# A change to a kernel

A Trainium2 kernel in Tile for eight cores. Each change is traced through the code before it is run; then its result is given, and at the end why.

## The inputs

From the reference program:

~~~python
D_MODEL = 1024
BATCH = 1
SEQ = 1024
DEPTH = 1
MEM_LEN = 256
NORM_EPS = 1e-6
GDN_HEADS = 8
GDN_DK = 128
GDN_DV = 128
GDN_CONV = 4
GDN_CHUNK = 64
DIFF_HEADS = 8
DIFF_DH = 64
DIFF_Q_BLOCK = 128
MEM_HEADS = 4
MEM_DH = 256
N_BRANCH = 3
GDN_W = GDN_HEADS * GDN_DV
GDN_QKV_W = 2 * GDN_HEADS * GDN_DK + GDN_W
DIFF_W = DIFF_HEADS * 2 * DIFF_DH
MEM_W = MEM_HEADS * MEM_DH
IN_SPLITS = (GDN_QKV_W, GDN_HEADS, GDN_HEADS, GDN_W, DIFF_W, DIFF_W, DIFF_W, DIFF_W, MEM_W, MEM_W, N_BRANCH * D_MODEL)
IN_COLS = sum(IN_SPLITS)
kernel_name = "hybrid_gdn_diffattn_memxattn_gated_merge"
_drawn_inputs = setup_float32
def setup_float32(seed: int = 0) -> dict:
    key = jax.random.key(0)
    ks = jax.random.split(key, 20)
    f32 = jnp.float32
    nrm = lambda k, shape, scale: jax.random.normal(k, shape, f32) * scale
    x = nrm(ks[0], (BATCH, SEQ, D_MODEL), 1.0)
    mem = nrm(ks[1], (BATCH, MEM_LEN, D_MODEL), 1.0)
    pre_norm_w = 1.0 + nrm(ks[2], (DEPTH, D_MODEL), 0.02)
    post_norm_w = 1.0 + nrm(ks[3], (DEPTH, D_MODEL), 0.02)
    w_in = nrm(ks[4], (DEPTH, D_MODEL, IN_COLS), D_MODEL ** -0.5)
    gdn_conv_w = nrm(ks[5], (DEPTH, GDN_CONV, GDN_QKV_W), GDN_CONV ** -0.5)
    gdn_a_log = jnp.log(jax.random.uniform(ks[6], (DEPTH, GDN_HEADS), f32, 1.0, 16.0))
    dt = jnp.exp(jax.random.uniform(ks[7], (DEPTH, GDN_HEADS), f32, math.log(1e-3), math.log(1e-1)))
    gdn_dt_bias = dt + jnp.log(-jnp.expm1(-dt))
    gdn_norm_w = 1.0 + nrm(ks[8], (DEPTH, GDN_DV), 0.02)
    diff_lambda = nrm(ks[9], (DEPTH, 4, DIFF_DH), 0.1)
    diff_norm_w = 1.0 + nrm(ks[10], (DEPTH, 2 * DIFF_DH), 0.02)
    mem_norm_w = 1.0 + nrm(ks[11], (DEPTH, D_MODEL), 0.02)
    w_mem_kv = nrm(ks[12], (DEPTH, D_MODEL, 2 * MEM_W), D_MODEL ** -0.5)
    w_br_gdn = nrm(ks[13], (DEPTH, GDN_W, D_MODEL), GDN_W ** -0.5)
    w_br_diff = nrm(ks[14], (DEPTH, DIFF_W, D_MODEL), DIFF_W ** -0.5)
    w_br_mem = nrm(ks[15], (DEPTH, MEM_W, D_MODEL), MEM_W ** -0.5)
    w_out = nrm(ks[16], (DEPTH, D_MODEL, D_MODEL), D_MODEL ** -0.5)
    return {"x": x, "mem": mem, "pre_norm_w": pre_norm_w, "post_norm_w": post_norm_w, "w_in": w_in, "gdn_conv_w": gdn_conv_w, "gdn_a_log": gdn_a_log, "gdn_dt_bias": gdn_dt_bias, "gdn_norm_w": gdn_norm_w, "diff_lambda": diff_lambda, "diff_norm_w": diff_norm_w, "mem_norm_w": mem_norm_w, "w_mem_kv": w_mem_kv, "w_br_gdn": w_br_gdn, "w_br_diff": w_br_diff, "w_br_mem": w_br_mem, "w_out": w_out}
def setup_float32(seed=0):
    import zlib
    import numpy as np
    out = dict(_drawn_inputs(seed))
    spreads = {}
    factors = {'post_norm_w': 4.244,
     'gdn_norm_w': 4.863,
     'diff_lambda': 5.746,
     'diff_norm_w': 5.578,
     'mem_norm_w': 8.0}
    for name, (base, spread) in spreads.items():
        noise = np.random.default_rng([zlib.crc32(name.encode()), seed]).standard_normal(out[name].shape)
        drawn = base * np.exp(spread * noise) if base else spread * noise
        out[name] = __import__('jax').numpy.asarray(drawn.astype(out[name].dtype))
    for name, factor in factors.items():
        out[name] = (out[name] * factor).astype(out[name].dtype)
    return out
def setup_inputs():
    return {k: jnp.asarray(v).astype(jnp.bfloat16) for k, v in setup_float32(0).items()}
~~~

## The kernel

This version passes the check below. Parts that the changes do not touch are left out, as marked.

~~~python
import math
import numpy as np
import ml_dtypes
import concourse.bass as bass
from concourse import mybir
from concourse.libnrt import (
    PhysicalAddress,
    TRN2_NUM_CORES_PER_NODE,
    get_dma_mask_from_physical,
    logical_to_physical_core_id,
)
from concourse.kernels.custom_comms.operand import DstId, remote_transfer
BF = mybir.dt.bfloat16
F32 = mybir.dt.float32
AF = mybir.ActivationFunctionType
ALU = mybir.AluOpType
AX = mybir.AxisListType.X
GROUPS = [list(range(8))]
EPS = 1e-6
def input_shard_spec():
    return {}
def _tables():
    i = np.arange(128)
    cols = [np.eye(128)]
    cols.append(np.where(i[None, :] > i[:, None], -1e30, 0.0))
    cols.append((i[:, None] > i[None, :]).astype(np.float64))
    cols.append((i[None, :] >= i[:, None]).astype(np.float64))
    for b in (2, 4, 8, 16, 32, 64):
        j, n = i[:, None], i[None, :]
        ok = (j // (2 * b) == n // (2 * b)) & (j % (2 * b) < b) & (n % (2 * b) >= b)
        cols.append(-ok.astype(np.float64))
    n, j = i[:, None], i[None, :]
    cols.append(-((j // 2 == n // 2) & (j % 2 == 0) & (n % 2 == 1)).astype(np.float64))
    cb = np.concatenate(cols, axis=1).astype(ml_dtypes.bfloat16)
    u = (i[:, None] <= i[None, :]).astype(np.float32)
# ... lines 36 to 41 left out
    bias[8, :, 0:2] = 1.0
    return cb, u, bias.astype(ml_dtypes.bfloat16)
def kernel(tc, ins, outs):
    nc = tc.nc
    V, S, G, T = nc.vector, nc.scalar, nc.gpsimd, nc.tensor
    SP = nc.sync
    x = ins["x"]
    w_in = ins["w_in"]
    out = outs[0]
    pid = nc.partition_id()
    cb_np, u_np, bias_np = _tables()
    cb_d = nc.inline_tensor(cb_np, name="cb_tab")
    u_d = nc.inline_tensor(u_np, name="u_tab")
    bias_d = nc.inline_tensor(bias_np, name="bias_tab")
    with (
        tc.sbuf_pool(name="wb", bufs=7) as wb,
        tc.sbuf_pool(name="cst", bufs=1) as cst,
        tc.sbuf_pool(name="tp", bufs=12) as tp,
        tc.sbuf_pool(name="f4", bufs=2) as f4p,
        tc.sbuf_pool(name="wk1", bufs=1) as wk1,
        tc.sbuf_pool(name="m4", bufs=2) as m4,
        tc.sbuf_pool(name="up", bufs=3) as up,
        tc.sbuf_pool(name="wk", bufs=2) as wk,
        tc.psum_pool(name="g", bufs=3) as g_pool,
        tc.psum_pool(name="pj", bufs=2) as pj_pool,
        tc.psum_pool(name="sc", bufs=1) as sc_pool,
        tc.psum_pool(name="sm", bufs=1) as sm_pool,
    ):
        def wtile(name):
            return wb.tile([128, 8, 512], BF, name=name, tag="wbig")
        def c2k(name, shape=[128, 8, 128], dt=BF):
            return cst.tile(shape, dt, name=name)
        def t2k(name):
            return tp.tile([128, 8, 128], BF, name=name, tag="t")
        def u2k(name, shape=[128, 8, 128]):
            return up.tile(shape, BF, name=name, tag="u")
        def f4(name, shape=[128, 8, 128], dt=F32):
            return f4p.tile(shape, dt, name=name, tag="f4")
        def pj(name="pjt"):
            return pj_pool.tile([128, 512], F32, name=name, tag="pj")
        def gt(name, shape=[128, 4, 128], dt=F32):
            return g_pool.tile(shape, dt, name=name, tag="g")
        def sct(name):
            return sc_pool.tile([128, 1024], F32, name=name, tag="sc")
        def smt(name, shape=[128, 8, 128]):
            return sm_pool.tile(shape, BF, name=name, tag="sm")
        def small(name, n=8, dt=F32):
            return cst.tile([128, n], dt, name=name)
        f2 = lambda t: t[:].rearrange("p a b -> p (a b)")
        flat = lambda ap: ap.rearrange("p a b -> p (a b)")
        flip = [0]
        def evac(o, i):
            flip[0] ^= 1
            if flip[0]:
                S.copy(o, i)
            else:
                V.tensor_copy(o, i)
        cb = cst.tile([128, 11, 128], BF, name="cb")
        ident, causal, strictL, upI = cb[:, 0, :], cb[:, 1, :], cb[:, 2, :], cb[:, 3, :]
        one_t = cst.tile([128, 1], BF, name="one_t")
        V.memset(one_t[:], 1.0)
        ones = one_t[:, 0:1]
        onesb = ones.to_broadcast([128, 128])
        lvl = {l: cb[:, 3 + l, :] for l in range(1, 7)}
        neg1 = cb[:, 10, :]
        xts = [wb.tile([128, 4, 1024], BF, name=f"xt{a}", tag="wbig") for a in range(2)]
        hT = cst.tile([128, 8, 1024], BF, name="hT")
        xr = x[0].rearrange("(t p) d -> p t d", p=128)
        wT3 = wb.tile([128, 3, 8, 128], BF, name="wT3", tag="wbig")
        wDK = wb.tile([128, 2, 8, 128], BF, name="wDK", tag="wbig")
        wR = wb.tile([128, 8, 384], BF, name="wR", tag="wbig")
        wTn = lambda n_: wT3[:, n_, :, :] if n_ < 3 else wDK[:, n_ - 3, :, :]
        prowA = cst.tile([8, 128], BF, name="prowA")
        prowB = cst.tile([12, 128], BF, name="prowB")
        prowC = cst.tile([10, 128], BF, name="prowC")
# ... lines 117 to 121 left out
        wab = cst.tile([128, 8, 16], BF, name="wab")
        u32 = cst.tile([128, 128], F32, name="u32")
        lamb = cst.tile([128, 2, 2, 64], BF, name="lamb")
        def load_x(a):
            SP.dma_start(xts[a // 2][:, 2 * (a % 2) : 2 * (a % 2) + 2, :], xr[:, 2 * a : 2 * a + 2, :])
        def load_w(dst, base, mult, width, eng=SP):
            eng.dma_start(
                dst,
                w_in[0, :, bass.ds(pid * mult + base, width)].rearrange("(k p) c -> p k c", p=128),
            )
        load_x(0)
        SP.dma_start(cb[:, 0, :], cb_d[:, 0:128])
        SP.dma_start(prowA[:], ins["pre_norm_w"][0].rearrange("(k p) -> k p", p=128))
        load_x(1)
        load_w(wTn(1), 1024, 128, 128)
        load_x(2)
        load_x(3)
        for n_ in range(3):
            SP.dma_start(
                prowB[4 * n_ : 4 * n_ + 4, :], ins["gdn_conv_w"][0, :, bass.ds(pid * 128 + 1024 * n_, 128)]
            )
        load_w(wTn(0), 0, 128, 128)
        load_w(wTn(2), 2048, 128, 128)
        SP.dma_start(wab[:], w_in[0, :, 3072:3088].rearrange("(k p) c -> p k c", p=128))
        SP.dma_start(adb[:, 0:1], ins["gdn_a_log"][0, bass.ds(pid, 1)].partition_broadcast(128))
        SP.dma_start(adb[:, 1:2], ins["gdn_dt_bias"][0, bass.ds(pid, 1)].partition_broadcast(128))
        SP.dma_start(u32[:], u_d[:, :])
        SP.dma_start(cb[:, 1:11, :], cb_d[:, 128:1408].rearrange("p (a b) -> p a b", b=128))
        load_w(wTn(3), 4112, 128, 128)
        load_w(wTn(4), 5136, 128, 128)
        load_w(wR[:, :, 0:128], 3088, 128, 128)
        load_w(wR[:, :, 128:256], 7184, 128, 128)
        load_w(wR[:, :, 256:384], 6160, 128, 128)
        SP.dma_start(prowC[0:8, :], ins["mem_norm_w"][0].rearrange("(k p) -> k p", p=128))
        SP.dma_start(prowC[8:9, :], ins["gdn_norm_w"][0].unsqueeze(0))
        SP.dma_start(prowC[9:10, :], ins["diff_norm_w"][0].unsqueeze(0))
        SP.dma_start(lamb[:], ins["diff_lambda"][0].rearrange("(a b) d -> a b d", a=2).partition_broadcast(128))
        kA = c2k("kA")
        qA = c2k("qA")
        kB = c2k("kB")
        qB = c2k("qB")
        bsl = bias_d[bass.ds(pid, 1), 0, :, :].rearrange("a r s -> (a r) s")
        SP.dma_start(f2(kA)[64:128, :], bsl)
        SP.dma_start(f2(kB)[0:64, :], bsl)
        SP.dma_start(f2(qA)[64:128, :], bias_d[8, 1, :, :])
        SP.dma_start(f2(qB)[0:64, :], bias_d[8, 1, :, :])
        memt = m4.tile([128, 2, 1024], BF, name="memt", tag="m4")
        SP.dma_start(memt[:], ins["mem"][0].rearrange("(t p) d -> p t d", p=128))
        hid = pid // 2
        par = pid % 2
        wkv = wtile("wkv")
        wkvd = ins["w_mem_kv"][0].rearrange("(k p) c -> p k c", p=128)
        SP.dma_start(wkv[:, :, 0:256], wkvd[:, :, bass.ds(hid * 256, 256)])
        SP.dma_start(wkv[:, :, 256:512], wkvd[:, :, bass.ds(hid * 256 + 1024, 256)])
        wmq = wtile("wmq")
        wir = w_in[0].rearrange("(k p) c -> p k c", p=128)
        SP.dma_start(wmq[:, :, 0:256], wir[:, :, bass.ds(hid * 256 + 8208, 256)])
        SP.dma_start(wmq[:, :, 256:512], wir[:, :, bass.ds(hid * 256 + 9232, 256)])
        mhalf = small("mhalf", 8)
        V.memset(mhalf[:], -0.5)
        def rsqrt(dst, src, n):
            G.tensor_tensor(dst, src, mhalf[:, 0:n], ALU.pow)
        rcv = {key: c2k(f"rcv_{key}") for key in ("gdn", "diff", "mem")}
        oT_gdn = c2k("oT_gdn")
        y = c2k("y")
        fo = c2k("fo")
        oT_diff = c2k("oT_diff")
        Zt = {1: rcv["gdn"], 2: oT_gdn, 3: y, 4: fo, 5: oT_diff}
        def columns(dst, rows, n):
            pt = smt("ptc", [128, 128])
            T.transpose(pt[:, 0:n], rows[:], ident[0:n, 0:n])
            V.tensor_copy(dst[:], pt[:, 0:n])
# ... lines 194 to 197 left out
        Rb = cst.tile([128, 1024], BF, name="Rb")
        pre = []
        for n_ in range(3):
            p_ = tp.tile([128, 1028], BF, name=f"pre{n_}", tag="t")
            V.memset(p_[:, 0:4], 0.0)
            pre.append(p_)
        def rows(pr):
            return xts[pr // 2][:, 2 * (pr % 2) : 2 * (pr % 2) + 2, :]
        def square(pr, st):
            if st:
                junk = wk.tile([128, 1024], BF, name="junkd", tag="pd")
            else:
                junk = wk1.tile([128, 1024], BF, name="junk", tag="junk")
            xv = rows(pr)[:, st, :]
            c = 2 * pr + st
            if st:
                V.scalar_tensor_tensor(junk[:], xv, 1.0, xv, ALU.mult, ALU.mult, accum_out=ss[:, c : c + 1])
            else:
                S.activation(junk[:], xv, AF.Square, accum_out=ss[:, c : c + 1])
        def turn(pr):
            pts = []
            for kh in range(2):
                pt = gt("pt", [128, 4, 256], BF)
                for kk_ in range(4):
                    k = 4 * kh + kk_
                    for st in range(2):
                        T.transpose(
                            pt[:, kk_, st * 128 : st * 128 + 128], rows(pr)[:, st, k * 128 : (k + 1) * 128], ident
                        )
                pts.append(pt)
            return pts
        def turned(pr, pts):
            cols = slice(pr * 256, pr * 256 + 256)
            V.tensor_tensor(
                hT[:, 0:4, cols], pts[0][:], prew[:, 0:4].unsqueeze(2).to_broadcast([128, 4, 256]), ALU.mult
            )
            for kk_ in range(4):
                S.activation(hT[:, 4 + kk_, cols], pts[1][:, kk_, :], AF.Copy, scale=prew[:, 4 + kk_ : 5 + kk_])
        def rstd(hf):
            sl = slice(4 * hf, 4 * hf + 4)
            V.tensor_scalar(m2[:, sl], ss[:, sl], 1.0 / 1024, EPS, ALU.mult, ALU.add)
            rsqrt(rs[:, sl], m2[:, sl], 4)
        def spread(hf):
            dg = wk.tile([128, 4, 128], BF, name="dg", tag="dg")
            for st in range(4):
                V.tensor_scalar(dg[:, st, :], ident, rs[:, 4 * hf + st : 4 * hf + st + 1], None, ALU.mult)
            rp = sct("rp")
            T.matmul(rp[:, 0:512], onesb, flat(dg[:]), start=True, stop=True)
            S.copy(Rb[:, hf * 512 : hf * 512 + 512], rp[:, 0:512])
        def project(n_, half, ps, ks):
            for k in ks:
                T.matmul(ps[:], wTn(n_)[:, k, :], hT[:, k, half * 512 : half * 512 + 512], start=k == 0, stop=k == 7)
        def projected(n_, half, ps):
            V.tensor_tensor(
                pre[n_][:, 4 + half * 512 : 4 + half * 512 + 512], ps[:], Rb[:, half * 512 : half * 512 + 512], ALU.mult
            )
        s2k = t2k("s2k")
# ... lines 255 to 260 left out
        A = t2k("A")
        X = t2k("X")
        XT = t2k("XT")
# ... lines 264 to 267 left out
        def silu2(dst, ps):
            th = wk.tile([128, 512], BF, name="cth", tag="cth")
            S.activation(th[:], ps, AF.Tanh, scale=0.5)
            V.scalar_tensor_tensor(dst, th[:], 1.0, ps, ALU.add, ALU.mult)
        def conv_rows(n_, hf, dst):
            cps = gt("cps")
            for c in range(4):
                o = 1 + (4 * hf + c) * 128
                for t in range(4):
                    T.matmul(cps[:, c, :], pre[n_][:, o + t : o + t + 128], diag[:, 4 * n_ + t, :], start=t == 0, stop=t == 3)
            silu2(flat(dst[:, 4 * hf : 4 * hf + 4, :]), flat(cps[:]))
        bc4 = lambda ap: ap.unsqueeze(2).to_broadcast([128, 4, 128])
        halves = [(hf, slice(4 * hf, 4 * hf + 4)) for hf in range(2)]
        def norm_k(hf):
            cs = slice(4 * hf, 4 * hf + 4)
            V.tensor_tensor(sq[:, cs, :], s2k[:, cs, :], s2k[:, cs, :], ALU.mult)
            V.tensor_reduce(ssq[:, cs], sq[:, cs, :], AX, ALU.add)
            V.tensor_scalar(rr[:, cs], ssq[:, cs], 4 * EPS, None, ALU.add)
            rsqrt(rr[:, cs], rr[:, cs], 4)
        def scaled_k(hf):
            for c in range(4 * hf, 4 * hf + 4):
                V.tensor_scalar(kn[:, c, :], s2k[:, c, :], rr[:, c : c + 1], None, ALU.mult)
        EG = t2k("EG")
# ... lines 291 to 294 left out
        E = t2k("E")
        EL = t2k("EL")
        EU = t2k("EU")
        def spread_g(hf):
            Gb = gt("Gb")
            for c in range(4):
                T.matmul(Gb[:, c, :], g[:, 4 * hf + c : 4 * hf + c + 1].to_broadcast([128, 128]), u32[:], start=True, stop=True)
            return Gb
        def decay(hf, Gb):
            cs = slice(4 * hf, 4 * hf + 4)
            V.tensor_tensor(aD[:, cs, :], Gb[:], Gc[:, cs].unsqueeze(2).to_broadcast([128, 4, 128]), ALU.subtract)
            V.tensor_tensor(kdl[:, cs], Gb[:, :, 127], Gc[:, cs], ALU.subtract)
            S.activation(EG[:, cs, :], Gb[:], AF.Exp)
            S.activation(gl[:, cs], Gb[:, :, 127], AF.Exp)
            V.scalar_tensor_tensor(flat(aD[:, cs, :]), flat(aD[:, cs, :]), -1.0, flat(aD[:, cs, :]), ALU.mult, ALU.max)
            S.activation(E[:, cs, :], aD[:, cs, :], AF.Exp, scale=-1.0)
            G.tensor_tensor(EL[:, cs, :], E[:, cs, :], strictL.unsqueeze(1).to_broadcast([128, 4, 128]), ALU.mult)
        def turn_k(hf, cs):
            pt = gt("pt2", [128, 4, 128], BF)
            for c in range(4):
                T.transpose(pt[:, c, :], kn[:, 4 * hf + c, :], ident)
            S.copy(kT[:, cs, :], pt[:])
        def pair_k(hf, cs):
            kk = gt("kk")
            for c in range(4):
                T.matmul(kk[:, c, :], kT[:, 4 * hf + c, :], kT[:, 4 * hf + c, :], start=True, stop=True)
            for c in range(4):
                ci = 4 * hf + c
                V.scalar_tensor_tensor(A[:, ci, :], kk[:, c, :], beta[:, ci : ci + 1], EL[:, ci, :], ALU.mult, ALU.mult)
            V.tensor_tensor(X[:, cs, :], A[:, cs, :], neg1.unsqueeze(1).to_broadcast([128, 4, 128]), ALU.mult)
            V.tensor_tensor(X[:, cs, :], X[:, cs, :], ident.unsqueeze(1).to_broadcast([128, 4, 128]), ALU.add)
        def turn_x(hf, cs):
            pt = gt("pt3", [128, 4, 128], BF)
            for c in range(4):
                T.transpose(pt[:, c, :], X[:, 4 * hf + c, :], ident)
            return S.copy(XT[:, cs, :], pt[:])
        ET = mybir.EngineType
# ... lines 332 to 369 left out
        diag = cst.tile([128, 12, 128], BF, name="diag")
        for n_ in (1, 0, 2):
# ... lines 372 to 379 left out
        ab = cst.tile([128, 8, 2], F32, name="ab")
        am, aab, ex, thb, ln = small("am"), small("aab"), small("ex"), small("thb"), small("ln")
        sp, g, beta, bq = small("sp"), small("g"), small("beta"), small("bq")
        eal, Gc, eG, be = small("eal", 1), small("Gc"), small("eG"), small("be")
# ... lines 384 to 441 left out
        def scale_k(hf):
            cs = slice(4 * hf, 4 * hf + 4)
            G.tensor_tensor(vbk[:, cs, 128:256], kn[:, cs, :], bc4(be[:, cs]), ALU.mult)
            G.tensor_tensor(kd[:, cs, :], kn[:, cs, :], bc4(kds[:, cs]), ALU.mult)
            G.tensor_tensor(dgl[:, cs, :], ident.unsqueeze(1).to_broadcast([128, 4, 128]), bc4(gl[:, cs]), ALU.mult)
        def do_v(hf):
            cs = slice(4 * hf, 4 * hf + 4)
            conv_rows(2, hf, s2v)
            G.tensor_tensor(vbk[:, cs, 0:128], s2v[:, cs, :], bc4(bq[:, cs]), ALU.mult)
        def do_q(hf):
            cs = slice(4 * hf, 4 * hf + 4)
            ps = gt("qps")
            for t in range(4):
                T.matmul(flat(ps[:]), diag[:, t, :], pre[0][:, 1 + hf * 512 + t : 1 + hf * 512 + t + 512], start=t == 0, stop=t == 3)
            silu2(flat(qT[:, cs, :]), flat(ps[:]))
            G.tensor_tensor(sqq[:, cs, :], qT[:, cs, :], qT[:, cs, :], ALU.mult)
            G.tensor_tensor(qdT[:, cs, :], qT[:, cs, :], EG[:, cs, :], ALU.mult)
        def do_aq(hf):
            cs = slice(4 * hf, 4 * hf + 4)
            kq = gt("kq")
            for c in range(4):
                T.matmul(kq[:, c, :], kT[:, 4 * hf + c, :], qT[:, 4 * hf + c, :], start=True, stop=True)
            V.tensor_tensor(AqT[:, cs, :], kq[:], EU[:, cs, :], ALU.mult)
            qn2 = gt("qn2")
            for c in range(4):
                T.matmul(qn2[:, 0, c : c + 1], sqq[:, 4 * hf + c, :], ones, start=True, stop=True)
            V.tensor_scalar(wq[:, cs], qn2[:, 0, 0:4], 128.0 * EPS, 4.0 * EPS * 128.0 * EPS, ALU.mult, ALU.add)
        with tc.issue_after(pool_mark.ins):
            scale_k(0)
            scale_k(1)
        between = {1: (do_v, 0), 2: (do_v, 1), 3: (do_q, 0), 4: (do_q, 1), 5: (do_aq, 0), 6: (do_aq, 1)}
        def colsel(ap, b, part):
            return ap.rearrange("p (m t b) -> p m t b", t=2, b=b)[:, :, part, :]
        def colsel4(ap, b, part):
            return ap.rearrange("p c (m t b) -> p c m t b", t=2, b=b)[:, :, :, part, :]
        for l in range(1, 7):
            b = 2**l
            m = 64 // b
            packed = lambda ap: ap.rearrange("p c (m b) -> p c m b", b=b)
            packed1 = lambda ap: ap.rearrange("p (m b) -> p m b", b=b)
            msk = colsel(lvl[l], b, 1).unsqueeze(1).to_broadcast([128, 4, m, b])
            Z = Zt[l] if l < 6 else t2k("Z6")
            for hf, cs in halves:
# ... lines 485 to 505 left out
        MT = t2k("MT")
        PT = t2k("PT")
# ... lines 508 to 514 left out
        for hf in range(2):
            cs = slice(4 * hf, 4 * hf + 4)
            mp = gt("mp")
            for c in range(4):
# ... lines 519 to 530 left out
        def step(c):
            ps = gt("sps")
            T.matmul(ps[:, 0, :], kd[:, c, :], uw[:, c, 0:128], start=True, stop=False)
            T.matmul(ps[:, 0, :], MT[:, c, :], St[:, c, :], start=False, stop=True)
            V.tensor_copy(St[:, c + 1, :], ps[:, 0, :])
        N = TRN2_NUM_CORES_PER_NODE
        phys = [[logical_to_physical_core_id(lg, nd, trn_type="TRN2") for lg in range(N)] for nd in range(4)]
        def a2a(src, name):
            dst = rcv[name]
            with tc.collective(replica_groups=GROUPS, shared_outs=[dst[:]], sems=1, stream=name) as cc:
                (recv,) = cc.sems
                for arm in tc.SwitchCoreId([mybir.EngineType.Pool], n=4 * N):
                    lg = arm.logical
                    me = lg % 8
                    table = phys[arm.node_id_4]
                    peers = []
                    for r in range(8):
                        to = table[lg - me + r]
                        mask = get_dma_mask_from_physical(int(arm) % N, to)
                        peers.append((bin(mask).count("1"), r, to, mask))
                    taken = 0
                    transfers = []
                    for _, r, to, mask in sorted(peers):
                        free = [e for e in range(16) if (mask & ~taken) >> e & 1][:2]
                        assert len(free) == 2
                        mine = sum(1 << e for e in free)
                        taken |= mine
                        pa = PhysicalAddress.from_phys(to)
                        transfers.append(
                            remote_transfer(
                                dst_ids=[DstId(rid=pa.rid, pnc=pa.pnc)],
                                dma_engine_mask=mine,
                                remote_sem=recv.sem,
                                src=src[:, r, :],
                                dst=dst[:, me, :],
                            )
                        )
                    cc.remote_dma_fused(transfers)
                cc.wait_inc(recv, 16, acquire=[dst[:]])
        for n_, (da, db, sc_) in ((3, (qA, qB, 0.125)), (4, (kA, kB, 1.0))):
            for half in range(2):
                ps = pj()
                for k in range(8):
                    T.matmul(ps[:], wTn(n_)[:, k, :], hT[:, k, half * 512 : half * 512 + 512], start=k == 0, stop=k == 7)
                hs_ = slice(half * 512, half * 512 + 512)
                V.scalar_tensor_tensor(f2(da)[0:64, hs_], ps[0:64, :], sc_, Rb[0:64, hs_], ALU.mult, ALU.mult)
                V.scalar_tensor_tensor(f2(db)[64:128, hs_], ps[64:128, :], sc_, Rb[64:128, hs_], ALU.mult, ALU.mult)
        zz = cst.tile([128, 8, 256], BF, name="zz")
        zs, dzs = zz[:, :, 0:128], zz[:, :, 128:256]
        vd = c2k("vd")
        for st2 in range(2):
            ps = pj()
            for s4 in range(4):
                st = 4 * st2 + s4
                for k in range(8):
                    T.matmul(ps[:, s4 * 128 : s4 * 128 + 128], hT[:, k, st * 128 : (st + 1) * 128], wR[:, k, 256:384], start=k == 0, stop=k == 7)
            for s4 in range(4):
                st = 4 * st2 + s4
                S.mul(vd[:, st, :], ps[:, s4 * 128 : s4 * 128 + 128], rs[:, st : st + 1])
        hsel = cst.tile([128, 8, 512], BF, name="hsel")
        with tc.high_priority(offset=-4000):
            with tc.issue_after(pool_mark.ins):
                for k in range(8):
                    G.tensor_tensor(
                        hsel[:, k, :].rearrange("p (r j) -> p r j", r=8),
                        hT[:, k, :].rearrange("p (r j) -> p r j", r=8)[:, :, bass.ds(par * 64, 64)],
                        Rb[:].rearrange("p (r j) -> p r j", r=8)[:, :, bass.ds(par * 64, 64)],
                        ALU.mult,
                    )
            ms = small("ms", 2)
            dgm = wk.tile([128, 4, 128], BF, name="dgm", tag="dg")
            for st in range(2):
                junk = wk1.tile([128, 1024], BF, name="junk", tag="junk")
                with tc.issue_after(act_mark.ins):
                    S.activation(junk[:], memt[:, st, :], AF.Square, accum_out=ms[:, st : st + 1])
            V.tensor_scalar(ms[:], ms[:], 1.0 / 1024, EPS, ALU.mult, ALU.add)
# ... lines 607 to 609 left out
            mT = m4.tile([128, 8, 256], BF, name="mT", tag="m4")
            for k2 in range(4):
                pt = pj("ptm")
                for kk_ in range(2):
                    k = 2 * k2 + kk_
                    for st in range(2):
                        T.matmul(pt[:, kk_ * 256 + st * 128 : kk_ * 256 + st * 128 + 128], memt[:, st, k * 128 : (k + 1) * 128], dgm[:, st, :], start=True, stop=True)
                for kk_ in range(2):
                    k = 2 * k2 + kk_
                    S.activation(mT[:, k, :], pt[:, kk_ * 256 : kk_ * 256 + 256], AF.Copy, scale=mnw[:, k : k + 1])
            mkT = cst.tile([128, 2, 256], BF, name="mkT")
            mv = cst.tile([128, 2, 256], BF, name="mv")
            for d in range(2):
                ps = pj()
                for k in range(8):
                    T.matmul(ps[:, 0:256], wkv[:, k, d * 128 : d * 128 + 128], mT[:, k, :], start=k == 0, stop=k == 7)
                S.copy(mkT[:, d, :], ps[:, 0:256])
                ps = pj()
                for k in range(8):
                    T.matmul(ps[:, 0:256], mT[:, k, d * 128 : d * 128 + 128], wkv[:, k, 256:512], start=k == 0, stop=k == 7)
                S.copy(mv[:, d, :], ps[:, 0:256])
            mqT = u2k("mqT", [128, 2, 512])
            mzs = u2k("mzs", [128, 2, 512])
            for d in range(4):
                ps = pj()
                for k in range(8):
                    T.matmul(ps[:], wmq[:, k, d * 128 : d * 128 + 128], hsel[:, k, :], start=k == 0, stop=k == 7)
                if d < 2:
                    S.mul(mqT[:, d, :], ps[:], 1.0 / 16)
                else:
                    th = wk.tile([128, 512], BF, name="mth", tag="mth")
                    S.activation(th[:], ps[:], AF.Tanh, scale=0.5)
                    V.scalar_tensor_tensor(mzs[:, d - 2, :], th[:], 1.0, ps[:], ALU.add, ALU.mult)
        hown = c2k("hown")
        def wload(src, name):
            r = []
            for hh in range(2):
                t = wtile(f"{name}{hh}")
                SP.dma_start(t[:], src[:, :, hh * 512 : hh * 512 + 512])
                r.append(t)
            return r
        wg = [wload(wir[:, :, 10256 + 1024 * b : 10256 + 1024 * (b + 1)], f"wg{b}") for b in range(3)]
        wbr = {
            key: wload(ins[f"w_br_{key}"][0].rearrange("(k p) c -> p k c", p=128), f"wbr_{key}")
            for key in ("mem", "gdn", "diff")
        }
        wo = wload(ins["w_out"][0].rearrange("(k p) c -> p k c", p=128), "wo")
        pw = cst.tile([128, 1024], BF, name="pw")
        SP.dma_start(pw[:], ins["post_norm_w"][0].partition_broadcast(128))
        lp = cst.tile([128, 2, 64], F32, name="lp")
        V.tensor_tensor(lp[:], lamb[:, :, 0, :], lamb[:, :, 1, :], ALU.mult)
        ls = small("ls", 2)
        V.tensor_reduce(ls[:], lp[:], AX, ALU.add)
        le = small("le", 2)
        S.activation(le[:], ls[:], AF.Exp)
        nlam = small("nlam", 1)
        V.tensor_tensor(nlam[:], le[:, 1:2], le[:, 0:1], ALU.subtract)
        lam_init = 0.8 - 0.6 * math.exp(-0.3 * 0)
        V.tensor_scalar(nlam[:], nlam[:], -lam_init, None, ALU.add)
        od = c2k("od")
        sums = cst.tile([128, 2, 8], F32, name="sums")
        hd = small("hd")
        for i in range(8):
            nk = (i + 1) * 128
            mx = wk.tile([128, 2], F32, name="mx", tag="mx")
            ps_ = []
            def scores(dst, qq, kk_):
                for c0 in range(0, nk, 512):
                    c1 = min(nk, c0 + 512)
                    last = c1 == nk
                    T.matmul(dst[:, c0:c1], qq[:, i, :], f2(kk_)[:, c0:c1], start=True, stop=not last)
                    if last:
                        T.matmul(dst[:, nk - 128 : nk], ident, causal, start=False, stop=True)
            if i < 4:
                sc = sct("sc")
                scores(sc[:, 0:512], qA, kA)
                scores(sc[:, 512:1024], qB, kB)
                V.tensor_reduce(mx[:], sc[:].rearrange("p (m n) -> p m n", m=2)[:, :, 0:nk], AX, ALU.max, negate=True)
            for m, (qq, kk_) in enumerate(((qA, kA), (qB, kB))):
# ... lines 689 to 695 left out
                p_ = wk.tile([128, 1024], BF, name=f"p{m}", tag=f"p{m}")
                S.activation(p_[:, 0:nk], scv, AF.Exp, bias=mx[:, m : m + 1], accum_out=sums[:, m, i : i + 1])
                ps_.append(p_)
            cf = wk.tile([128, 1], F32, name="cf", tag="cf")
            rc = wk.tile([128, 1], F32, name="rc", tag="rc")
            V.reciprocal(rc[:], sums[:, 1, i : i + 1])
            V.tensor_scalar(cf[:], rc[:], sums[:, 0, i : i + 1], nlam[:, 0:1], ALU.mult, ALU.mult)
            pd = wk.tile([128, 1024], BF, name="pd", tag="pd")
            V.scalar_tensor_tensor(pd[:, 0:nk], ps_[1][:, 0:nk], cf[:, 0:1], ps_[0][:, 0:nk], ALU.mult, ALU.add)
            pt = smt("pt5")
            for kb in range(i + 1):
                T.transpose(pt[:, kb, :], pd[:, kb * 128 : (kb + 1) * 128], ident)
            pT = wk.tile([128, 8, 128], BF, name="pT", tag="pT")
            S.copy(pT[:, 0 : i + 1, :], pt[:, 0 : i + 1, :])
            po = sm_pool.tile([128, 512], F32, name="po", tag="sm")
            for kb in range(i + 1):
                T.matmul(po[:, 0:128], pT[:, kb, :], vd[:, kb, :], start=kb == 0, stop=kb == i)
            S.copy(od[:, i, :], po[:, 0:128])
            sqd = wk.tile([128, 128], BF, name="sqd", tag="jo")
            V.scalar_tensor_tensor(sqd[:], od[:, i, :], 1.0, od[:, i, :], ALU.mult, ALU.mult, accum_out=hd[:, i : i + 1])
        for st2 in range(4):
            ps = pj()
            for s4 in range(2):
                st = 2 * st2 + s4
                for k in range(8):
                    T.matmul(ps[:, s4 * 256 : s4 * 256 + 256], hT[:, k, st * 128 : (st + 1) * 128], wR[:, k, 0:256], start=k == 0, stop=k == 7)
            th = wk.tile([128, 512], BF, name="th", tag="cth")
            for s4 in range(2):
                st = 2 * st2 + s4
                S.activation(th[:, s4 * 256 : s4 * 256 + 256], ps[:, s4 * 256 : s4 * 256 + 256], AF.Tanh, scale=rs5[:, st : st + 1])
            V.scalar_tensor_tensor(flat(zz[:, 2 * st2 : 2 * st2 + 2, :]), th[:], 1.0, ps[:], ALU.add, ALU.mult)
        def mem_scores():
            pmT = u2k("pmT", [128, 2, 512])
            mx = small("mxm", 4)
            sm4 = small("smm", 4)
            pm = tp.tile([128, 4, 256], BF, name="pm", tag="t")
            for s2 in range(2):
                sc3 = gt("scm", [128, 2, 256])
                for s1 in range(2):
                    st = 2 * s2 + s1
                    for d in range(2):
                        T.matmul(sc3[:, s1, :], mqT[:, d, st * 128 : st * 128 + 128], mkT[:, d, :], start=d == 0, stop=d == 1)
                V.tensor_reduce(mx[:, 2 * s2 : 2 * s2 + 2], sc3[:], AX, ALU.max, negate=True)
                for s1 in range(2):
                    st = 2 * s2 + s1
                    S.activation(pm[:, st, :], sc3[:, s1, :], AF.Exp, bias=mx[:, st : st + 1], accum_out=sm4[:, st : st + 1])
                V.reciprocal(sm4[:, 2 * s2 : 2 * s2 + 2], sm4[:, 2 * s2 : 2 * s2 + 2])
                for s1 in range(2):
                    st = 2 * s2 + s1
                    V.tensor_scalar(pm[:, st, :], pm[:, st, :], sm4[:, st : st + 1], 0.5, ALU.mult, ALU.mult)
            for s2 in range(2):
                pt = gt("pt7", [128, 2, 256], BF)
                for s1 in range(2):
                    st = 2 * s2 + s1
                    for d in range(2):
                        T.transpose(pt[:, d, s1 * 128 : s1 * 128 + 128], pm[:, st, d * 128 : d * 128 + 128], ident)
                S.copy(pmT[:, :, s2 * 256 : s2 * 256 + 256], pt[:])
            return pmT
        oTm = c2k("oTm")
        def mem_out(pmT):
            for d in range(2):
                ps = gt("pv")
                for mb in range(2):
                    T.matmul(flat(ps[:]), mv[:, mb, d * 128 : d * 128 + 128], pmT[:, mb, :], start=mb == 0, stop=mb == 1)
                V.tensor_tensor(
                    oTm[:, :, d * 64 : d * 64 + 64],
                    flat(ps[:]).rearrange("p (r j) -> p r j", r=8),
                    mzs[:, d, :].rearrange("p (r j) -> p r j", r=8),
                    ALU.mult,
                )
        mem_out(mem_scores())
        a2a(oTm, "mem")
        hs = small("hs")
        on = t2k("on")
        for hf, cs in halves:
# ... lines 771 to 773 left out
            for c in range(4):
# ... lines 775 to 777 left out
                junk = wk.tile([128, 128], BF, name="jo", tag="jo")
                S.activation(junk[:], ops[:, c, :], AF.Square, scale=128.0**-0.5, accum_out=hs[:, ci : ci + 1])
            V.tensor_tensor(hs[:, cs], hs[:, cs], wq[:, cs], ALU.add)
            V.tensor_tensor(hs[:, cs], hs[:, cs], m2[:, cs], ALU.mult)
            rsqrt(hs[:, cs], hs[:, cs], 4)
            for c in range(4):
                ci = 4 * hf + c
                V.scalar_tensor_tensor(on[:, ci, :], ops[:, c, :], hs[:, ci : ci + 1], zs[:, ci, :], ALU.mult, ALU.mult)
        for hf, cs in halves:
            pt = gt("pt4", [128, 4, 128], BF)
            for c in range(4):
                T.transpose(pt[:, c, :], on[:, 4 * hf + c, :], ident)
            V.tensor_scalar(oT_gdn[:, cs, :], pt[:], gnw, 0.5, ALU.mult, ALU.mult)
        a2a(oT_gdn, "gdn")
        V.tensor_tensor(
            hown[:],
            hT[:, :, bass.ds(pid * 128, 128)],
            Rb[:, bass.ds(pid * 128, 128)].unsqueeze(1).to_broadcast([128, 8, 128]),
            ALU.mult,
        )
        thg = cst.tile([128, 3, 8, 128], BF, name="thg")
        def gates(b):
            for q4 in range(2):
                ps = pj()
                for dd in range(4):
                    d = q4 * 4 + dd
                    for k in range(8):
                        T.matmul(
                            ps[:, dd * 128 : dd * 128 + 128],
                            wg[b][d // 4][:, k, dd * 128 : dd * 128 + 128],
                            hown[:, k, :],
                            start=k == 0,
                            stop=k == 7,
                        )
                S.activation(
                    thg[:, b, q4 * 4 : q4 * 4 + 4, :],
                    ps[:].rearrange("p (a b) -> p a b", a=4),
                    AF.Tanh,
                    scale=0.5,
                )
        gates(0)
        s0sq = small("s0sq")
        ond = wk.tile([128, 8, 128], BF, name="ond", tag="pd")
        for lo, hi in ((0, 6), (6, 8)):
            cc_ = slice(lo, hi)
            V.tensor_tensor(s0sq[:, cc_], sums[:, 0, cc_], sums[:, 0, cc_], ALU.mult)
            V.tensor_scalar(s0sq[:, cc_], s0sq[:, cc_], EPS, None, ALU.mult)
            V.scalar_tensor_tensor(hd[:, cc_], hd[:, cc_], 1.0 / 128, s0sq[:, cc_], ALU.mult, ALU.add)
            V.tensor_tensor(hd[:, cc_], hd[:, cc_], m2[:, cc_], ALU.mult)
            rsqrt(hd[:, cc_], hd[:, cc_], hi - lo)
            for c in range(lo, hi):
                V.scalar_tensor_tensor(ond[:, c, :], od[:, c, :], hd[:, c : c + 1], dzs[:, c, :], ALU.mult, ALU.mult)
            pt = gt("pt4d", [128, hi - lo, 128], BF)
            for c in range(lo, hi):
                T.transpose(pt[:, c - lo, :], ond[:, c, :], ident)
            V.tensor_scalar(oT_diff[:, cc_, :], pt[:], dnw, 0.5 * (1.0 - lam_init), ALU.mult, ALU.mult)
        a2a(oT_diff, "diff")
        SP.dma_start(f2(fo), x[0, bass.ds(pid * 128, 128), :])
        gates(1)
        gates(2)
        for n_, (key, gi) in enumerate((("mem", 2), ("gdn", 0), ("diff", 1))):
            for q4 in range(2):
                ps = pj()
                for dd in range(4):
                    d = q4 * 4 + dd
                    for k in range(8):
                        if key == "mem":
                            rhs = rcv[key][:, (k // 2) * 2 : (k // 2) * 2 + 2, (k % 2) * 64 : (k % 2) * 64 + 64]
                        else:
                            rhs = rcv[key][:, k, :]
                        T.matmul(
                            ps[:, dd * 128 : dd * 128 + 128],
                            wbr[key][d // 4][:, k, dd * 128 : dd * 128 + 128],
                            rhs,
                            start=k == 0,
                            stop=k == 7,
                        )
                qs = slice(q4 * 4, q4 * 4 + 4)
                if n_ == 0:
                    V.scalar_tensor_tensor(flat(y[:, qs, :]), flat(thg[:, gi, qs, :]), 1.0, ps[:], ALU.add, ALU.mult)
                else:
                    tmp = wk.tile([128, 512], BF, name="ytmp", tag="mth")
                    V.scalar_tensor_tensor(tmp[:], flat(thg[:, gi, qs, :]), 1.0, ps[:], ALU.add, ALU.mult)
                    V.tensor_tensor(flat(y[:, qs, :]), flat(y[:, qs, :]), tmp[:], ALU.add)
        fs = small("fs", 4)
        fin = m4.tile([128, 1024], F32, name="fin", tag="m4")
        fof = f2(fo)
        pofs = [gt("po_out"), gt("po_out2")]
        for half in range(2):
            hsl = slice(half * 512, half * 512 + 512)
            for d in range(8):
                T.matmul(flat(pofs[half][:]), y[:, d, :], wo[half][:, d, :], start=d == 0, stop=d == 7)
            junk = wk1.tile([128, 1024], BF, name="junk", tag="junk")
            S.activation(junk[:, 0:512], flat(pofs[half][:]), AF.Square, accum_out=fs[:, half : half + 1])
            V.tensor_tensor(fin[:, hsl], flat(pofs[half][:]), pw[:, hsl], ALU.mult)
            if half == 0:
                V.tensor_scalar(fs[:, 0:1], fs[:, 0:1], 1.0 / 1024, 4 * EPS, ALU.mult, ALU.add)
        V.tensor_scalar(fs[:, 2:3], fs[:, 1:2], 1.0 / 1024, fs[:, 0:1], ALU.mult, ALU.add)
        rsqrt(fs[:, 3:4], fs[:, 2:3], 1)
        for half in range(2):
            hsl = slice(half * 512, half * 512 + 512)
            V.scalar_tensor_tensor(fof[:, hsl], fin[:, hsl], fs[:, 3:4], fof[:, hsl], ALU.mult, ALU.add)
        with tc.collective(replica_groups=GROUPS, shared_outs=[hT[:]], sems=2) as cc:
            for arm in tc.SwitchCoreId([mybir.EngineType.Pool], n=4 * N):
                lg = arm.logical
                table = phys[arm.node_id_4]
                dst = table[lg - lg % 8]
                to = PhysicalAddress.from_phys(dst)
                for half in range(2):
                    cc.remote_dma(
                        hT[:, lg % 8, half * 512 : half * 512 + 512],
                        fof[:, half * 512 : half * 512 + 512],
                        remote_sem=cc.sems[half],
                        pid=to.pnc,
                        routing_id=to.rid,
                        dma_engine_mask=get_dma_mask_from_physical(int(arm) % 128, dst),
                    )
                if lg % 8 == 0:
                    total = sum(bin(get_dma_mask_from_physical(table[lg + r], dst)).count("1") for r in range(8))
                    for half in range(2):
                        cc.wait_inc(cc.sems[half], total, acquire=[hT[:, :, half * 512 : half * 512 + 512]])
        outr = out[0].rearrange("(r p) f -> p r f", p=128)
        SP.dma_start(outr[:, :, 0:512], hT[:, :, 0:512])
        S.dma_start(outr[:, :, 512:1024], hT[:, :, 512:1024])
~~~

## The check

Each version is built for the chip and then run in the instruction-level simulator with its race detector on. The run must end, and the outputs must be finite and agree with the reference within bounds. A version can fail by a data race, a semaphore race, a deadlock, NaN or inf, wrong values, a read of memory that it has not written, or a refusal by the build. The simulator fills memory that was never written with NaN and refuses most reads of bytes that still belong to an earlier tile. Tile gives a tile its slot at its first write; tiles of one tag take their slots in the order in which the code first writes them, while other ready work may be reordered; a deadlock over slots is found when the kernel is built.

## Change 1, to the kernel above

~~~diff
--- before.py
+++ after.py
@@ -54,7 +54,7 @@
     u_d = nc.inline_tensor(u_np, name="u_tab")
     bias_d = nc.inline_tensor(bias_np, name="bias_tab")
     with (
-        tc.sbuf_pool(name="wb", bufs=7) as wb,
+        tc.sbuf_pool(name="wb", bufs=8) as wb,
         tc.sbuf_pool(name="cst", bufs=1) as cst,
         tc.sbuf_pool(name="tp", bufs=12) as tp,
         tc.sbuf_pool(name="f4", bufs=2) as f4p,
@@ -177,6 +177,8 @@
         wir = w_in[0].rearrange("(k p) c -> p k c", p=128)
         SP.dma_start(wmq[:, :, 0:256], wir[:, :, bass.ds(hid * 256 + 8208, 256)])
         SP.dma_start(wmq[:, :, 256:512], wir[:, :, bass.ds(hid * 256 + 9232, 256)])
+        hsel = wtile("hsel")
+        V.memset(hsel[:, 0, 0:1], 0.0)
         mhalf = small("mhalf", 8)
         V.memset(mhalf[:], -0.5)
         def rsqrt(dst, src, n):
@@ -567,18 +569,18 @@
                         )
                     cc.remote_dma_fused(transfers)
                 cc.wait_inc(recv, 16, acquire=[dst[:]])
-        for n_, (da, db, sc_) in ((3, (qA, qB, 0.125)), (4, (kA, kB, 1.0))):
-            for half in range(2):
-                ps = pj()
-                for k in range(8):
-                    T.matmul(ps[:], wTn(n_)[:, k, :], hT[:, k, half * 512 : half * 512 + 512], start=k == 0, stop=k == 7)
-                hs_ = slice(half * 512, half * 512 + 512)
-                V.scalar_tensor_tensor(f2(da)[0:64, hs_], ps[0:64, :], sc_, Rb[0:64, hs_], ALU.mult, ALU.mult)
-                V.scalar_tensor_tensor(f2(db)[64:128, hs_], ps[64:128, :], sc_, Rb[64:128, hs_], ALU.mult, ALU.mult)
+        def qk(n_, half):
+            da, db, sc_ = ((qA, qB, 0.125), (kA, kB, 1.0))[n_ - 3]
+            ps = pj()
+            for k in range(8):
+                T.matmul(ps[:], wTn(n_)[:, k, :], hT[:, k, half * 512 : half * 512 + 512], start=k == 0, stop=k == 7)
+            hs_ = slice(half * 512, half * 512 + 512)
+            V.scalar_tensor_tensor(f2(da)[0:64, hs_], ps[0:64, :], sc_, Rb[0:64, hs_], ALU.mult, ALU.mult)
+            V.scalar_tensor_tensor(f2(db)[64:128, hs_], ps[64:128, :], sc_, Rb[64:128, hs_], ALU.mult, ALU.mult)
         zz = cst.tile([128, 8, 256], BF, name="zz")
         zs, dzs = zz[:, :, 0:128], zz[:, :, 128:256]
         vd = c2k("vd")
-        for st2 in range(2):
+        def dv(st2):
             ps = pj()
             for s4 in range(4):
                 st = 4 * st2 + s4
@@ -587,7 +589,51 @@
             for s4 in range(4):
                 st = 4 * st2 + s4
                 S.mul(vd[:, st, :], ps[:, s4 * 128 : s4 * 128 + 128], rs[:, st : st + 1])
-        hsel = cst.tile([128, 8, 512], BF, name="hsel")
+        hown = c2k("hown")
+        V.tensor_tensor(
+            hown[:],
+            hT[:, :, bass.ds(pid * 128, 128)],
+            Rb[:, bass.ds(pid * 128, 128)].unsqueeze(1).to_broadcast([128, 8, 128]),
+            ALU.mult,
+        )
+        def wload(src, name):
+            r = []
+            for hh in range(2):
+                t = wtile(f"{name}{hh}")
+                SP.dma_start(t[:], src[:, :, hh * 512 : hh * 512 + 512])
+                r.append(t)
+            return r
+        wg = [wload(wir[:, :, 10256 + 1024 * b : 10256 + 1024 * (b + 1)], f"wg{b}") for b in range(3)]
+        wbr = {
+            key: wload(ins[f"w_br_{key}"][0].rearrange("(k p) c -> p k c", p=128), f"wbr_{key}")
+            for key in ("mem", "gdn", "diff")
+        }
+        wo = wload(ins["w_out"][0].rearrange("(k p) c -> p k c", p=128), "wo")
+        pw = cst.tile([128, 1024], BF, name="pw")
+        SP.dma_start(pw[:], ins["post_norm_w"][0].partition_broadcast(128))
+        thg = cst.tile([128, 3, 8, 128], BF, name="thg")
+        def gate(b, q4):
+            ps = pj()
+            for dd in range(4):
+                for k in range(8):
+                    T.matmul(
+                        ps[:, dd * 128 : dd * 128 + 128],
+                        wg[b][q4][:, k, dd * 128 : dd * 128 + 128],
+                        hown[:, k, :],
+                        start=k == 0,
+                        stop=k == 7,
+                    )
+            S.activation(
+                thg[:, b, q4 * 4 : q4 * 4 + 4, :], ps[:].rearrange("p (a b) -> p a b", a=4), AF.Tanh, scale=0.5
+            )
+        qk(3, 0)
+        dv(0)
+        qk(3, 1)
+        dv(1)
+        qk(4, 0)
+        gate(0, 0)
+        qk(4, 1)
+        gate(0, 1)
         with tc.high_priority(offset=-4000):
             with tc.issue_after(pool_mark.ins):
                 for k in range(8):
@@ -640,22 +686,6 @@
                     th = wk.tile([128, 512], BF, name="mth", tag="mth")
                     S.activation(th[:], ps[:], AF.Tanh, scale=0.5)
                     V.scalar_tensor_tensor(mzs[:, d - 2, :], th[:], 1.0, ps[:], ALU.add, ALU.mult)
-        hown = c2k("hown")
-        def wload(src, name):
-            r = []
-            for hh in range(2):
-                t = wtile(f"{name}{hh}")
-                SP.dma_start(t[:], src[:, :, hh * 512 : hh * 512 + 512])
-                r.append(t)
-            return r
-        wg = [wload(wir[:, :, 10256 + 1024 * b : 10256 + 1024 * (b + 1)], f"wg{b}") for b in range(3)]
-        wbr = {
-            key: wload(ins[f"w_br_{key}"][0].rearrange("(k p) c -> p k c", p=128), f"wbr_{key}")
-            for key in ("mem", "gdn", "diff")
-        }
-        wo = wload(ins["w_out"][0].rearrange("(k p) c -> p k c", p=128), "wo")
-        pw = cst.tile([128, 1024], BF, name="pw")
-        SP.dma_start(pw[:], ins["post_norm_w"][0].partition_broadcast(128))
         lp = cst.tile([128, 2, 64], F32, name="lp")
         V.tensor_tensor(lp[:], lamb[:, :, 0, :], lamb[:, :, 1, :], ALU.mult)
         ls = small("ls", 2)
@@ -713,7 +743,7 @@
             S.copy(od[:, i, :], po[:, 0:128])
             sqd = wk.tile([128, 128], BF, name="sqd", tag="jo")
             V.scalar_tensor_tensor(sqd[:], od[:, i, :], 1.0, od[:, i, :], ALU.mult, ALU.mult, accum_out=hd[:, i : i + 1])
-        for st2 in range(4):
+        def zdz(st2):
             ps = pj()
             for s4 in range(2):
                 st = 2 * st2 + s4
@@ -724,6 +754,10 @@
                 st = 2 * st2 + s4
                 S.activation(th[:, s4 * 256 : s4 * 256 + 256], ps[:, s4 * 256 : s4 * 256 + 256], AF.Tanh, scale=rs5[:, st : st + 1])
             V.scalar_tensor_tensor(flat(zz[:, 2 * st2 : 2 * st2 + 2, :]), th[:], 1.0, ps[:], ALU.add, ALU.mult)
+        for st2 in range(4):
+            zdz(st2)
+            if st2 < 2:
+                gate(1, st2)
         def mem_scores():
             pmT = u2k("pmT", [128, 2, 512])
             mx = small("mxm", 4)
@@ -789,33 +823,6 @@
                 T.transpose(pt[:, c, :], on[:, 4 * hf + c, :], ident)
             V.tensor_scalar(oT_gdn[:, cs, :], pt[:], gnw, 0.5, ALU.mult, ALU.mult)
         a2a(oT_gdn, "gdn")
-        V.tensor_tensor(
-            hown[:],
-            hT[:, :, bass.ds(pid * 128, 128)],
-            Rb[:, bass.ds(pid * 128, 128)].unsqueeze(1).to_broadcast([128, 8, 128]),
-            ALU.mult,
-        )
-        thg = cst.tile([128, 3, 8, 128], BF, name="thg")
-        def gates(b):
-            for q4 in range(2):
-                ps = pj()
-                for dd in range(4):
-                    d = q4 * 4 + dd
-                    for k in range(8):
-                        T.matmul(
-                            ps[:, dd * 128 : dd * 128 + 128],
-                            wg[b][d // 4][:, k, dd * 128 : dd * 128 + 128],
-                            hown[:, k, :],
-                            start=k == 0,
-                            stop=k == 7,
-                        )
-                S.activation(
-                    thg[:, b, q4 * 4 : q4 * 4 + 4, :],
-                    ps[:].rearrange("p (a b) -> p a b", a=4),
-                    AF.Tanh,
-                    scale=0.5,
-                )
-        gates(0)
         s0sq = small("s0sq")
         ond = wk.tile([128, 8, 128], BF, name="ond", tag="pd")
         for lo, hi in ((0, 6), (6, 8)):
@@ -833,8 +840,8 @@
             V.tensor_scalar(oT_diff[:, cc_, :], pt[:], dnw, 0.5 * (1.0 - lam_init), ALU.mult, ALU.mult)
         a2a(oT_diff, "diff")
         SP.dma_start(f2(fo), x[0, bass.ds(pid * 128, 128), :])
-        gates(1)
-        gates(2)
+        gate(2, 0)
+        gate(2, 1)
         for n_, (key, gi) in enumerate((("mem", 2), ("gdn", 0), ("diff", 1))):
             for q4 in range(2):
                 ps = pj()
~~~

### Trace

1. Hunks in order.
 - `wb` goes from `bufs=7` to `bufs=8`.
 - `hsel = wtile("hsel")` plus a one-element `V.memset`: tag `wbig`, SBUF.
 - The q/k loop becomes `qk(n_, half)`: tag `pj`, `wDK`, `qA/qB/kA/kB`.
 - The v loop becomes `dv(st2)`: `pj`, `wR`, `vd`. The `cst` tile `hsel` goes.
 - `hown`, `wload`, `wg`, `wbr`, `wo`, `pw` and `thg` move up, `gates(b)` becomes `gate(b, q4)`, and eight calls are interleaved before the high-priority block.
 - The old load block goes.
 - `zdz(st2)` replaces a loop, with `gate(1, st2)` after trips 0 and 1.
 - The old `hown`, `thg`, `gates(0)` block goes, and `gates(1)`, `gates(2)` become two `gate(2, ·)` calls.

2. Space. A `wbig` slot is 8·512·2 = 8192 bytes per partition, and `xt` is 4·1024·2 = 8192, so the pool's maximum is unchanged. The pool grows by 8192. The removed `cst` tile `hsel` was [128, 8, 512] BF, also 8192. `hown`, `thg` and `pw` only move. The net change is 0 bytes. PSUM is untouched: 3 `g` + 2 `pj` + 2 for `sc` + 1 `sm` = 8 banks.

3. First writes on tag `wbig`. In code order: xt0 and xt1 (`load_x`), with wT3, wDK, wR by `load_w`, then wkv, wmq, and now hsel by the memset. That is eight tiles on eight slots, so none of them waits for a release. The memset is what places hsel's first write before `wg00`. Without it, hsel's first write would be the Pool multiply, which now stands after all fourteen loads. The memset is a 2-byte write into SBUF by VectorE, which is legal.

4. Is all of hsel written before it is read? The Pool loop runs k = 0..7, and each trip writes `hsel[:, k, :]`, 8 groups of 64 columns = 512. The overlap with the memset at k = 0 is a write after a write on a tracked tile, and Tile makes that wait. The reader `hsel[:, k, :]` in the wmq matmuls follows in code. No byte stays unwritten.

5. The fourteen loads. The sequence is wg00, wg01, wg10, wg11, wg20, wg21, mem0, mem1, gdn0, gdn1, diff0, diff1, wo0, wo1, all on SP.
 - Taken in slot order, wg00 gets xt0 and wg01 gets xt1, both released by the printed `turn`/`square` readers, whose callers are in left-out lines. wg10 gets wT3, read by `project`. wg11 gets wDK, read by `qk`.
 - wg20 gets wR, last read by `zdz(3)`. wg21, mem0 and mem1 get wkv, wmq and hsel, last read in the high-priority block.
 - gdn0 and gdn1 then need wg00 and wg01, released by `gate(0, ·)`. diff0 and diff1 need wg10 and wg11, released by `gate(1, ·)`. wo0 and wo1 need wg20 and wg21, released by `gate(2, ·)`.

6. Can a gate wait on a load whose slot is released only by something behind that gate? The `pj` tag has two slots written in code order, so each is checked.
 - `gate(0, 0)` stands before `qk(4, 1)`, the last reader of wDK. It reads `wg[0][0]`, in xt0's slot. wDK is not involved.
 - `gate(0, 1)` stands before the high-priority block, which releases wkv, wmq and hsel. It reads `wg[0][1]`, in xt1's slot. No circle.
 - `gate(1, 0)` stands between `zdz(0)` and `zdz(1)` and reads wg10, third in line. `gate(1, 1)` reads wg11, fourth. `zdz(2)` and `zdz(3)` still hold wR, but wR is fifth.
 - If slots are handed out by whichever is free, then xt0, xt1, wT3 and wDK are all releasable without any `zdz`, so four loads can proceed in any case.
 - `gate(2, 0)` and `gate(2, 1)` need wg20 and wg21, and wR is released by `zdz(3)`, which precedes them. Every edge from a gate, through its load, to the reader that releases that load's slot points backwards in code.

7. Does anything else on SP stand behind a blocked load? After `wo1` come `pw` and then the `fo` load. `pw` is read only at `fin`, and the loaded values of `fo` at the last residual add. wo0 and wo1 wait for `gate(2, ·)`, and neither `pw` nor `fo` feeds that gate. No circle through the queue.

8. The high-priority block's `pj` tiles (`ptm`, the mkT/mv tiles, four mq tiles) come after `gate(0, 1)` in code. Their first writes follow it, which needs hown and wg01. hown needs hT and Rb, written by `turned` and `spread`, whose calls lie before line 370 or in left-out lines. The block's Pool multiplies already need the same hT and Rb, and nothing in the block feeds hown. Attention and `mem_scores` follow as they did.

9. Values of `qk`. `((qA, qB, 0.125), (kA, kB, 1.0))[n_ - 3]` gives qA, qB at n_ = 3 and kA, kB at 4. Calls (3,0), (3,1), (4,0), (4,1) cover both halves. The bias rows `f2(kA)[64:128]` and `f2(kB)[0:64]` are disjoint from the written `[0:64]` and `[64:128]`. `dv(0)` and `dv(1)` cover st 0..7. All calls precede the first `scores`.

10. Values of `gate`. The old index was `wg[b][d // 4]` with d = 4·q4 + dd, and d // 4 equals q4. The output slice `q4*4 : q4*4+4` and the rearrange a = 4 are the same. Each accumulation group starts at k = 0 and stops at k = 7 before the next column range opens in that bank. A later `start=True` clears bits but not data, and the finished columns are not accumulated again. The calls are (0,0), (0,1), (1,0), (1,1), (2,0), (2,1): all of `thg`, before the merge reads `thg[:, gi, qs, :]`.

11. Operands of the moved `hown`. Both inputs are SBUF at partition 0 and the output is SBUF, so the start quadrants agree. hT is rewritten only by the last collective, declared in `shared_outs`, which is later than every hown read.

12. Names. `pj`, `wir`, `wtile`, `hown`, `wg` and `thg` are bound before the first `gate` call, and `zdz` reads `rs5`, `wR` and `zz`, all earlier. `th` and `ps` become local, and later code binds its own. `zz` has all eight tiles written by `zdz(0..3)` before `zs` is read. The `cth` tag gets one tile per `zdz` call, as in the loop.

13. Removed waits. No semaphore is written by hand. The block removed after `a2a(oT_gdn, "gdn")` carried only tracked dependencies, and the collectives keep their order mem, gdn, diff, last.

14. Weighing. No data fault was found. The riskiest new access is wg11's slot against `gate(1, 1)` standing before `zdz(2)`. The wDK slot closes it, since it is released by `qk(4, 1)`, ahead of any `zdz`. The second is hsel sharing `wbig`, closed by `V.memset(hsel[:, 0, 0:1], 0.0)`. A pass is forecast, with a residue of risk in how the builder schedules the slots.

Verdict before the run: it passes the check (chance of passing: 86 in 100).

### Result

The version passed the check.

## Why change 1 passed

A near version deadlocked:

~~~text
concourse.bass_interp.DeadlockException: Deadlock detected!
Tile wbr_gdn0_1102 (needed by I-1103, InstDMACopy from kernel.py::602) is waiting for a slot of tag 'wbig' of pool 'wb' (bufs=8); all of that tag's slots are held by wR_145, wbr_mem0_1098, wbr_mem1_1100, wg10_1090, wg11_1092, wg20_1094, wg21_1096, wmq_196.
If the tiles on a line above must be live at the same time, raise bufs= for their tag or give some of them another tag.
Core 0, ins I-1105, InstDMACopy from kernel.py::602 deadlocked waiting for instruction I-1103, InstDMACopy from kernel.py::602 to start in instruction I-1105
[cut]
~~~

From that version to this one:

~~~diff
--- before.py
+++ after.py
@@ -179,4 +179,5 @@
         SP.dma_start(wmq[:, :, 256:512], wir[:, :, bass.ds(hid * 256 + 9232, 256)])
         hsel = wtile("hsel")
+        V.memset(hsel[:, 0, 0:1], 0.0)
         mhalf = small("mhalf", 8)
         V.memset(mhalf[:], -0.5)
~~~

The fragile place is `hsel`, which this change moves from its own `cst` tile into tag `wbig`. The settled rule is that a tile takes its slot at its first write, and that tiles of one tag are first written in code order.

`V.memset(hsel[:, 0, 0:1], 0.0)` is that first write. It comes right after the `wmq` loads, so `hsel` is the eighth tile on eight slots and precedes all fourteen `wload` tiles.

The near version lacks only this line. There, `hsel` is first written by the `G.tensor_tensor` loop, which stands after the loads, so it queues behind `wo1`. The message shows `wbr_gdn0` without a slot while `wmq`, `wR`, `wg10`, `wg11`, `wg20`, `wg21`, `wbr_mem0` and `wbr_mem1` hold all eight. `wmq` is freed only by matmuls that read `hsel[:, k, :]`, and `hsel` cannot be placed until `wbr_gdn0` and the later loads are.

The other holders cannot break the circle. `gate(1, ·)` and `zdz` take `pj` tiles after the block's four mq tiles, and the later readers of `wg2` and `wbr_mem` likewise follow. This part is read from the code; of the tiles, the printed message names only the waiting one and the holders.

In the kernel before the change, `hsel` had its own space in `cst` and could not wait on `wbig`.

On a chip. No chip run of this version is shown, and a pass in the simulator leaves that open.

The trace in hindsight. The forecast was right. Step 3 decided it: it counted eight tiles on eight slots and said that without the memset the first write "would be the Pool multiply, which now stands after all fourteen loads", which is what the near version met.

Step 5's handing out in slot order, as in "wg20 gets wR", is not how the slots go. The near version starts with one slot spare, so that order would give `wg21` the slot of `wR` and `wbr_mem1` that of `wmq`. Its message shows `wR` and `wmq` still held while `wg21` and `wbr_mem1` also hold slots, so a later tile does not wait for one particular earlier slot. Step 6 covered that with "whichever is free", so its close stands.

Step 14 ranked `wg11` first; the risk that the run confirms is the one it put second, `hsel`. The pass settles its remaining doubt about slot scheduling. Step 5's release of xt0 and xt1 rested partly on left-out lines.

To carry over. When a tile moves into a shared tag and a run of loads of that tag is moved ahead of its first real write, check where its first write falls in code order, and whether a slot holder ahead of it can be released only by a reader of that tile.
